# A change to a kernel

A Trainium2 kernel in raw Bass. Each change is traced through the code before it is run; then its result is given, and at the end why.

## The inputs

From the reference program:

~~~python
D_MODEL = 1024
BATCH = 1
SEQ = 512
DEPTH = 2
CHUNK = 64
N_EVEN = (DEPTH + 1) // 2
N_ODD = DEPTH // 2
D_MIX = D_MODEL
D_A = D_MIX // 2
A_HEADS = 8
A_HEAD_DIM = D_A // A_HEADS
A_CONV = 4
LRU_C = 8.0
D_B = D_MIX // 2
B_GROUPS = 8
B_GROUP_DIM = D_B // B_GROUPS
SGU_BLOCK = 128
N_HEADS = 16
HEAD_DIM = D_MODEL // N_HEADS
N_PREV_CHUNKS = 8
BAND = (N_PREV_CHUNKS + 1) * CHUNK
MAX_REL = 256
N_REL = 2 * MAX_REL + 1
D_FF = 2752
FFN_CONV = 3
EPS = 1e-6
NEG_INF = -1e30
kernel_name = "hybrid_rglru_sgu_bandattn_convffn"
~~~

The reference program's inputs, by name, type and shape:

~~~text
x: float32 [1, 512, 1024]
norm_ab: float32 [1, 1024]
w_in_ab: float32 [1, 1024, 2048]
lru_conv_w: float32 [1, 4, 512]
lru_conv_b: float32 [1, 512]
lru_gate_r_w: float32 [1, 8, 64, 64]
lru_gate_r_b: float32 [1, 512]
lru_gate_i_w: float32 [1, 8, 64, 64]
lru_gate_i_b: float32 [1, 512]
lru_lambda: float32 [1, 512]
sgu_ln_g: float32 [1, 512]
sgu_ln_b: float32 [1, 512]
sgu_w: float32 [1, 8, 128, 128]
sgu_b: float32 [1, 8, 128]
w_out_ab: float32 [1, 1024, 1024]
norm_attn: float32 [1, 1024]
w_qkv: float32 [1, 1024, 3072]
rel_bias: float32 [1, 16, 513]
w_o: float32 [1, 1024, 1024]
norm_ffn: float32 [2, 1024]
ffn_w_up: float32 [2, 1024, 5504]
ffn_conv_w: float32 [2, 3, 5504]
ffn_conv_b: float32 [2, 5504]
ffn_w_down: float32 [2, 2752, 1024]
norm_final: float32 [1024]
~~~

## The kernel

This version passes the check below. Parts that the changes do not touch are left out, as marked.

~~~python
from contextlib import ExitStack
import numpy as np
import concourse.bass as bass
from concourse import mybir
F32 = mybir.dt.float32
F32R = mybir.dt.float32r
ACT = mybir.ActivationFunctionType
ALU = mybir.AluOpType
P = 128
D = 1024
T = 512
KT = D // P
# ... lines 13 to 16 left out
D_A = 512
MT_A = D_A // P
# ... lines 19 to 25 left out
MASKED = 1e30
RAW = 6
RING = 3
UNIT = KT * P
FIRST = UNIT // 2
WARM_UP = 14
ROW = 2048
FIRST_TILES = [(unit, k) for unit in range(2) for k in range(KT)]
STAT_AT = 4
U_AX, U_BU = 0, 9
U_BV, U_GATES = [4, 5, 7, 8], 6
U_AG, U_SGU = [13, 14, 16, 17], 15
U_OUT = 18
U_UP = [U_OUT + KT, 0]
U_DOWN = [U_UP[0] + 2 * FF_PAIRS + 1, 0]
U_QKV = U_DOWN[0] + 3 * KT
U_WO = U_QKV + 3 * PAIRS
U_UP[1] = U_WO + KT
U_DOWN[1] = U_UP[1] + 2 * FF_PAIRS + 1
UNITS = U_DOWN[1] + 3 * KT
DOWN_KT = [8, 8, FF_KT - 16]
N_NORMS = 5
C_GAIN = 0
HALF = T // 2
OUT_POOL = 3
C_FFN = C_GAIN + N_NORMS * KT
FFN_COLS = FF_KT * 8
C_LRU = C_FFN + 2 * FFN_COLS
N_PARAMS = C_LRU + MT_A * 8
EXT = T + P
EXT_CLIP = T - MAX_REL - 1
STAT_BANK = 7
# ... lines 58 to 63 stand in the diff
SGU_BANKS = [4, 6, 7]
OUT_AHEAD = 2
UP_BANKS = [0, 1, 2, 5, 6, 7]
CONV_BANKS = [3, 4]
ATT_PROJ_BANKS = [0, 1]
SCORE_BANKS = [[2, 3], [4, 5], [6, 7]]
V_TAIL = 4
V_TAIL_FIRST = 6
FINAL_BANKS = [4, 5]
FINAL_STAT_BANKS = [7, 6]
V_BANK = 7
AV_BANKS = [2, 7]
RES_BANKS = [[6, 2] + [3, 4] * 3, [3, 4] * 4, [0, 1] + [3, 4] * 3, [3, 4] * 4]
Y_ORDER = [4, 5, 6, 7, 0, 1, 2, 3]
SCORE_GROUPS = [[(3, 0)], [(2, 0), (0, 384)], [(1, 0)]]
SCORE_STEPS = [(hh, i) for hh in range(2) for group in SCORE_GROUPS for i, _ in group]
P_OFF = [0, 128, 384, 768]
P_COLS = 1280
TR_GROUPS = [[(hh, i, j) for i, j in blocks] for hh in range(2)
             for blocks in ([(0, 0), (1, 0), (2, 0), (3, 0)], [(1, 1), (2, 1), (3, 1), (3, 3)])]
TR_GROUPS.append([(hh, i, 2) for hh in range(2) for i in (2, 3)])
TR_BANKS = [2, 4, 3, 5, 6]
TR_EACH = 1 + len(TR_GROUPS)
KEY_OFF = [0, 512, 1024, 896]
class Steps:
    def __init__(self, sem):
        self.sem, self.n, self.turn, self.per = sem, 0, None, 0
    def enter(self, turn, per):
        self.turn, self.per, self.at = turn, per, self.n
    def leave(self, turns):
        assert self.n - self.at == self.per, (self.n - self.at, self.per)
        self.n, self.turn = self.at + turns * self.per, None
    def value(self):
        return self.n if self.turn is None else self.turn * self.per + self.n
def trunk(nc, x_in, weights, params, rel_rev, ln_g, ln_b, sgu_b, out):
    ctx = ExitStack()
    with ctx:
        def persistent(name, shape, dt):
            return ctx.enter_context(nc.sbuf_tensor(name, shape, dt))
        def sem(name):
            return ctx.enter_context(nc.semaphore(name))
# ... lines 105 to 120 left out
        lru_rate = small[:, 18:22]
        ln_mv = small[:, 22:30].rearrange("p (n c) -> p n c", c=2)
        ln_var = small[:, 30:34]
        ln_rstd = small[:, 34:38]
        ln_tmp = small[:, 38:42]
# ... lines 126 to 131 left out
        lru_rate2 = small[:, 62:66]
# ... lines 133 to 136 left out
        with ExitStack() as phase:
# ... lines 138 to 144 left out
            mxh = mixer("mxh", [P, MT_A, T], F32R)
            mxl = mixer("mxl", [P, MT_A, T], F32R)
            axc = mixer("axc", [P, MT_A, T], F32)
            rec = mixer("rec", [P, MT_A, T], F32)
            vg = mixer("vg", [P, MT_A, T], F32)
            gu = mixer("gu", [P, T], F32)
            lng = mixer("lng", [P, D_A], F32)
            lnb = mixer("lnb", [P, D_A], F32)
# ... lines 153 to 172 left out
            kh = att_mem("kh", [P, T], F32R)
            kl = att_mem("kl", [P, T], F32R)
            vv = att_mem("vv", [P, 4, 2, P], F32R)
            pth = att_mem("pth", [P, 2, P_COLS], F32R)
            ptl = att_mem("ptl", [P, 2, P_COLS], F32R)
            p_sb = att_mem("p_sb", [P, 2, P_COLS], F32)
            q_sb = att_mem("q_sb", [P, T], F32)
            k_sb = att_mem("k_sb", [P, T], F32)
            v_sb = att_mem("v_sb", [P, T], F32)
            o_sb = att_mem("o_sb", [P, T], F32)
            bias = att_mem("bias", [P, 2, 2, T], F32)
        bank = [ctx.enter_context(nc.psum_tensor(f"bank{i}", [P, T], F32)) for i in range(8)]
        ext_d = nc.dram_tensor("ext_scratch", (HEADS, EXT), F32).ap()
        bias_d = nc.dram_tensor("bias_scratch", (HEADS, P, T), F32).ap()
        raw_in = [sem(f"raw_in{i}") for i in range(RAW)]
        x_in_sem = [sem(f"x_in{i}") for i in range(KT)]
        half_in = [sem(f"half_in{i}") for i in range(2)]
        half_hi, half_lo, warm_ready, lru_in = (sem(n) for n in ("half_hi", "half_lo", "warm_ready", "lru_in"))
        gains_in, rate_done = sem("gains_in"), sem("rate_done")
        par_in, rel_in, ext_out, bias_out = sem("par_in"), sem("rel_in"), sem("ext_out"), sem("bias_out")
        mask_out, ln_in, out_done = sem("mask_out"), sem("ln_in"), sem("out_done")
        bias_in = [sem(f"bias_in{i}") for i in range(2)]
        w_hi, w_lo, w_used = sem("w_hi"), sem("w_lo"), sem("w_used")
        x_ready, x_hi, x_lo, x_sq, x_acc = (sem(n) for n in ("x_ready", "x_hi", "x_lo", "x_sq", "x_acc"))
        stat_mm, root_done, col_done, spread_mm, rstd_done = (
            sem(n) for n in ("stat_mm", "root_done", "col_done", "spread_mm", "rstd_done"))
        dve_step, pool_step = sem("dve_step"), sem("pool_step")
        const_done, ident_done, maskt_done, ext_done = (
            sem(n) for n in ("const_done", "ident_done", "maskt_done", "ext_done"))
        lam_abs, lam_exp, ax_scaled, ax_tap, ax_conv, ax_hi, ax_lo = (
            sem(n) for n in ("lam_abs", "lam_exp", "ax_scaled", "ax_tap", "ax_conv", "ax_hi", "ax_lo"))
# ... lines 204 to 211 stand in the diff
        up_free, conv_done, silu_done, prod_done, act_hi, act_lo = (
            [sem(f"{n}{layer}") for layer in range(2)]
            for n in ("up_free", "conv_done", "silu_done", "prod_done", "act_hi", "act_lo"))
        qkv_out, qk_hi, qk_lo, score_mm, score_out, exp_done, p_norm = (
            sem(n) for n in ("qkv_out", "qk_hi", "qk_lo", "score_mm", "score_out", "exp_done", "p_norm"))
        ptr_mm, ptr_hi, ptr_lo, av_mm, o_half, o_sum, o_hi, o_lo, rsum_inv = (
            sem(n) for n in ("ptr_mm", "ptr_hi", "ptr_lo", "av_mm", "o_half", "o_sum", "o_hi", "o_lo", "rsum_inv"))
        final_mm, x_last, final_sq, out_dve, out_pool = (
            sem(n) for n in ("final_mm", "x_last", "final_sq", "out_dve", "out_pool"))
        def gain(norm, m):
            return par[:, bass.ds(m + (C_GAIN + norm * KT), 1)] if not isinstance(m, int) \
                else par[:, C_GAIN + norm * KT + m:C_GAIN + norm * KT + m + 1]
        def lru_par(m, k):
            return par[:, C_LRU + 8 * m + k:C_LRU + 8 * m + k + 1]
        def tile_of(buf, m):
            return buf[:, m] if isinstance(m, int) else buf[:, bass.ds(m, 1), :]
        def proj_bank(c, turn, which):
            if (c, turn, which) == (0, 0, 2):
                return V_BANK
            return ATT_PROJ_BANKS[(c + which) % 2]
        def score_bank(c, turn, g, hh):
            if (c, turn, g, hh) == (0, 0, 2, 1):
                return ATT_PROJ_BANKS[0]
            return SCORE_BANKS[g][hh]
        def transposed(buf, t):
            if t == TR_EACH - 1:
                return buf[:, :, 1024:1280]
            return buf[:, (t - 1) // 2, 512 * ((t - 1) % 2):512 * ((t - 1) % 2) + 512]
        def transposed_bank(t):
            src = bank[V_BANK if t == 0 else TR_BANKS[t - 1]][:]
            return src.rearrange("p (h n) -> p h n", h=2) if t == TR_EACH - 1 else src
        block = ctx.enter_context(nc.Block())
        @block.sync
        def _(sp):
# ... lines 246 to 270 left out
            sp.dma_start(lnb[:], bass.AP(ln_b.tensor, 0, [[0, P], [1, D_A]])).then_inc(ln_in, 16)
# ... lines 272 to 300 left out
        def _(pool):
            steps = Steps(pool_step)
            def link(ins):
                ins.then_inc(pool_step, 1)
                steps.n += 1
                pool.wait_ge(pool_step, steps.value())
            def split_lo(c, turn=0):
                pool.wait_ge(w_hi, c + 1 + RAW * turn)
                low, high = (w[:, c % RING].rearrange("p k c -> p (k c)") for w in (wl, wh))
                nc.gpsimd.tensor_tensor(low[:, 0:FIRST], raw[:, c % RAW, 0:FIRST], high[:, 0:FIRST], ALU.subtract)
                nc.gpsimd.tensor_tensor(low[:, FIRST:], raw[:, c % RAW, FIRST:], high[:, FIRST:],
                                        ALU.subtract).then_inc(w_lo, 1)
# ... lines 313 to 315 left out
            link(nc.gpsimd.memset(ident[:], 0.0))
            nc.gpsimd.affine_select(out=ident[:], in_=ident[:], compare_op=ALU.not_equal, fill=1.0, base=0,
                                    pattern=[[-1, P]], channel_multiplier=1).then_inc(ident_done, 1)
            for c in range(2):
                low, high = (w[:, c].rearrange("p k c -> p (k c)") for w in (wl, wh))
                pool.wait_ge(half_hi, c + 1)
                nc.gpsimd.tensor_tensor(low[:, 0:FIRST], raw[:, c, 0:FIRST], high[:, 0:FIRST], ALU.subtract
                                        ).then_inc(half_lo, 1)
                pool.wait_ge(w_hi, c + 1)
                nc.gpsimd.tensor_tensor(low[:, FIRST:], raw[:, c, FIRST:], high[:, FIRST:], ALU.subtract
                                        ).then_inc(w_lo, 1)
            def conv_lo(m):
                pool.wait_ge(ax_hi, m + 1)
                nc.gpsimd.tensor_tensor(mxl[:, m], axc[:, m], mxh[:, m], ALU.subtract).then_inc(ax_lo, 1)
            def v_split_lo(n):
                pool.wait_ge(v_hi, n + 1)
                nc.gpsimd.tensor_tensor(mxl[:, n], vg[:, n], mxh[:, n], ALU.subtract).then_inc(v_lo, 1)
            def y_split_lo(s):
                y = Y_ORDER[s]
                pool.wait_ge(y_hi, s + 1)
                nc.gpsimd.tensor_tensor(yl[:, y], (rec if y < MT_A else vg)[:, y % MT_A], yh[:, y],
                                        ALU.subtract).then_inc(y_lo, 1)
            split_lo(2)
            nc.gpsimd.memset(maskt[:], MASKED).then_inc(maskt_done, 1)
            for c in range(3, 6):
                split_lo(c)
            conv_lo(0)
            split_lo(6)
            for m in range(1, MT_A):
                conv_lo(m)
            for c in range(7, 13):
                split_lo(c)
            v_split_lo(0)
            split_lo(13)
            v_split_lo(1)
            pool.wait_ge(raw_in[U_SGU % RAW], 16 * (U_SGU // RAW + 1))
            pool.wait_ge(w_lo, 14)
            pool.wait_ge(v_lo, 2)
            nc.gpsimd.memset(raw[CHUNK:P, U_SGU % RAW].rearrange("p (g i) -> p g i", g=GROUPS)[:, :, 0:CHUNK],
# ... lines 355 to 362 stand in the diff
            y_split_lo(1)
            split_lo(17)
            y_split_lo(2)
            y_split_lo(3)
            split_lo(18)
            y_split_lo(4)
            y_split_lo(5)
            split_lo(19)
            y_split_lo(6)
            y_split_lo(7)
            split_lo(20)
            assert U_OUT == 3 * RAW
            for c in range(U_OUT + 3, 4 * RAW):
                split_lo(c)
            with pool.Fori(1, UNITS // RAW - 3) as turn:
                for c in range(3 * RAW, 4 * RAW):
                    split_lo(c, turn)
            pool.wait_ge(x_hi, 5 * KT - 1)
            for half in range(2):
                pool.wait_ge(rstd_done, 5 + half)
                cols = slice(HALF * half, HALF * half + HALF)
                for m in range(OUT_POOL):
                    nc.gpsimd.tensor_tensor(x[:, m, cols], x[:, m, cols], rstd[:, cols], ALU.mult).then_inc(out_pool, 1)
        @block.scalar
        def _(act):
            def split_hi(c, turn=0):
                if c >= UNITS:
                    return
                act.wait_ge(raw_in[c % RAW], 16 * (c // RAW + 1) + 16 * turn)
                if c == U_SGU:
                    act.wait_ge(sgu_masked, 1)
                if c >= RING:
                    act.wait_ge(w_used, c - (RING - 1) + RAW * turn)
                nc.scalar.activation(wh[:, c % RING].rearrange("p k c -> p (k c)"), raw[:, c % RAW],
                                     ACT.Copy).then_inc(w_hi, 1)
            def norm_hi(norm, m):
                nc.scalar.activation(tile_of(xh, m), tile_of(x, m), ACT.Copy, scale=gain(norm, m)).then_inc(x_hi, 1)
            def square_free(norm, m):
                act.wait_ge(x_acc, norm * KT + m - 1)
            def norm_square(norm, m, even):
                xm = tile_of(x, m)
                nc.scalar.activation(tile_of(sq, even) if isinstance(m, int) else sq[:, even:even + 1, :],
                                     xm, ACT.Square).then_inc(x_sq, 1)
            def norm_tile(norm, m, even):
                xm = tile_of(x, m)
                square_free(norm, m)
                if norm < 4:
                    norm_hi(norm, m)
                norm_square(norm, m, even)
                if norm == 4:
                    nc.scalar.activation(xm, xm, ACT.Copy, scale=gain(norm, m)).then_inc(x_hi, 1)
            def statistics(norm):
                act.wait_ge(stat_mm, norm + 1)
                nc.scalar.activation(root, bank[STAT_BANK][:, 0:4], ACT.Sqrt, bias=eps).then_inc(root_done, 1)
                act.wait_ge(spread_mm, norm + 1)
                nc.scalar.activation(rstd[:], bank[STAT_BANK][:], ACT.Copy).then_inc(rstd_done, 1)
            def preload(func, at=None):
                nc.scalar.activation(idle2 if at is None else idle_mix[:, at:at + 1], idle, func)
            def half_hi_part(c):
                act.wait_ge(half_in[c], 16)
                nc.scalar.activation(wh[:, c].rearrange("p k c -> p (k c)")[:, 0:FIRST], raw[:, c, 0:FIRST],
                                     ACT.Copy).then_inc(half_hi, 1)
            def other_half_hi(c):
                act.wait_ge(raw_in[c], 16)
                nc.scalar.activation(wh[:, c].rearrange("p k c -> p (k c)")[:, FIRST:], raw[:, c, FIRST:],
                                     ACT.Copy).then_inc(w_hi, 1)
            def first_hi(m):
                act.wait_ge(x_in_sem[m], 16)
                norm_hi(0, m)
# ... lines 432 to 444 stand in the diff
            other_half_hi(1)
            split_hi(2)
            for m in range(KT):
                if m >= 5:
                    act.wait_ge(x_acc, m - 3)
                dst = bank[SQUARE_BANKS[(m - 1) % 4]] if m else acc
                nc.scalar.activation(dst[:], x[:, m], ACT.Square).then_inc(x_sq, 1)
            split_hi(3)
            split_hi(4)
            statistics(0)
            def conv_tap(m):
                act.wait_ge(ax_scaled, m + 1)
                nc.scalar.activation(bank[MIX_BANKS[m]][:], axp[:, m % 2, 3:3 + T], ACT.Identity,
                                     scale=lru_par(m, 3), bias=lru_par(m, 4)).then_inc(ax_tap, 1)
            def conv_hi(m):
                act.wait_ge(ax_conv, m + 1)
                nc.scalar.activation(mxh[:, m], axc[:, m], ACT.Copy).then_inc(ax_hi, 1)
            conv_tap(0)
            conv_tap(1)
            split_hi(5)
            conv_hi(0)
            conv_tap(2)
            conv_hi(1)
            conv_tap(3)
            split_hi(6)
            conv_hi(2)
            conv_hi(3)
            split_hi(7)
            def sigmoids(m):
                for g in range(2):
                    item = 2 * m + g
                    if item < 2 * MT_A - 1:
                        act.wait_ge(gates_mm, item + 1)
                    else:
                        act.wait_ge(w_used, U_GATES + 1)
                    ps = bank[MIX_BANKS[item % 4]][:]
                    nc.scalar.activation(ps if g else rec[:, m], ps, ACT.Sigmoid,
                                         bias=lru_par(m, 5 + g)).then_inc(gate_sig, 1)
            def tanh_rate(m):
                act.wait_ge(gate_sig, 2 * m + 1)
                nc.scalar.activation(expm[:, m], rec[:, m], ACT.Tanh, scale=lru_rate[:, m:m + 1]).then_inc(tanh_done, 1)
            preload(ACT.Sigmoid, 2)
            sigmoids(0)
            sigmoids(1)
            act.wait_ge(rate_done, 1)
            tanh_rate(0)
            tanh_rate(1)
            split_hi(8)
            sigmoids(2)
            sigmoids(3)
            tanh_rate(2)
            tanh_rate(3)
            for m in range(MT_A):
                if m >= 2:
                    act.wait_ge(ix_done, m + 1)
                nc.scalar.activation(bank[DECAY_BANKS[m]][:], rec[:, m], ACT.Exp, scale=lru_rate2[:, m:m + 1]
                                     ).then_inc(decay2_done, 1)
            split_hi(9)
            for m in range(MT_A):
                nc.scalar.activation(decay[:, m], rec[:, m], ACT.Exp, scale=lru_rate[:, m:m + 1]).then_inc(decay_done, 1)
            split_hi(10)
            preload(ACT.Gelu_apprx_tanh, 3)
            for n in range(4):
                if n < 3:
                    act.wait_ge(bv_mm, n + 1)
                else:
                    act.wait_ge(w_used, U_BV[3] + 1)
                ps = bank[BV_BANKS[n]][:]
                nc.scalar.activation(ps, ps, ACT.Gelu_apprx_tanh, scale=rstd_col[:, n:n + 1]).then_inc(gelu_v, 1)
            split_hi(11)
            preload(ACT.Sqrt, 4)
            act.wait_ge(ln_var_done, 1)
            nc.scalar.activation(ln_rstd, ln_var, ACT.Sqrt).then_inc(ln_root, 1)
            for m in range(MT_A):
                if m == 0:
                    act.wait_ge(expm_done, MT_A)
                if m >= 2:
                    act.wait_ge(u_done, m - 1)
                nc.scalar.activation(bank[ROOT_BANKS[m % 2]][:], expm[:, m], ACT.Sqrt, scale=-1.0).then_inc(expm_root, 1)
# ... lines 524 to 530 stand in the diff
                nc.scalar.activation(ps if m < MT_A - 1 else gu[:], ps, ACT.Gelu_apprx_tanh).then_inc(gelu_u, 1)
            def gelu_gate(m):
                act.wait_ge(ag_scaled, m + 1)
                ps = bank[AG_BANKS[m]][:]
                nc.scalar.activation(ps, ps, ACT.Gelu_apprx_tanh).then_inc(gelu_g, 1)
            def split_y(s):
                act.wait_ge(y_prod, s + 1)
                src = rec if Y_ORDER[s] < MT_A else vg
                nc.scalar.activation(yh[:, Y_ORDER[s]], src[:, Y_ORDER[s] % MT_A], ACT.Copy).then_inc(y_hi, 1)
            v_split_hi(0)
            v_split_hi(1)
            split_hi(13)
            v_split_hi(2)
            v_split_hi(3)
            preload(ACT.Gelu_apprx_tanh, 5)
            gelu_up(0)
            gelu_up(1)
            split_hi(14)
            gelu_up(2)
            split_hi(U_SGU)
            gelu_up(3)
            gelu_gate(0)
            split_hi(16)
            split_y(0)
            split_y(1)
            split_hi(17)
            for s in range(2, 5):
                split_y(s)
            gelu_gate(1)
            split_hi(18)
            split_y(5)
            gelu_gate(2)
# ... lines 563 to 573 left out
            def ffn(layer):
                preload(ACT.Silu)
                base = U_UP[layer]
                def gate_up(j, turn):
# ... lines 578 to 582 left out
                    nc.scalar.activation(tile_of(ah, j + 3 * turn),
                                         bank[CONV_BANKS[1]][:].rearrange("p (a t) -> p a t", a=1),
                                         ACT.Copy).then_inc(act_hi[layer], 1)
# ... lines 586 to 592 left out
                nc.scalar.activation(ah[0:FF_TAIL, FF_PAIRS], cu[0:FF_TAIL], ACT.Copy).then_inc(act_hi[layer], 1)
# ... lines 594 to 609 left out
            preload(ACT.Exp)
# ... lines 611 to 617 left out
            def split_qk(c, turn, which):
                act.wait_ge(qkv_out, 3 * c + which + 1 + 6 * turn)
                nc.scalar.activation((kh if which else qh)[:], (k_sb if which else q_sb)[:],
                                     ACT.Copy).then_inc(qk_hi, 1)
            def exponentials(c, turn):
                for s, (hh, i) in enumerate(SCORE_STEPS):
                    act.wait_ge(score_out, 8 * c + s + 1 + 16 * turn)
                    blk = p_sb[:, hh, P_OFF[i]:P_OFF[i] + P * (i + 1)]
                    nc.scalar.activation(blk, blk, ACT.Exp, scale=-1.0, bias=neg_min[:, 4 * hh + i:4 * hh + i + 1],
                                         accum_out=psums[:, 4 * hh + i:4 * hh + i + 1]).then_inc(exp_done, 1)
            def split_transposed(c, turn, t):
# ... lines 629 to 631 left out
                if t == 0:
                    nc.scalar.activation(vv[:, :, :, 0:HD], transposed_bank(t).rearrange("p (j h d) -> p j h d", j=4, h=2),
                                         ACT.Copy).then_inc(ptr_hi, 1)
                    return
                nc.scalar.activation(transposed(pth, t), transposed_bank(t), ACT.Copy).then_inc(ptr_hi, 1)
            def half_o(c, turn, hh):
# ... lines 638 to 641 left out
                nc.scalar.activation(o_sb[half], bank[AV_BANKS[hh]][other, :], ACT.Copy).then_inc(o_half, 1)
            def split_o(c, turn):
                act.wait_ge(o_sum, 2 * c + 2 + 4 * turn)
                pair = c + 2 * turn
                if isinstance(turn, int):
                    nc.scalar.activation(oh[:, pair], o_sb[:], ACT.Copy).then_inc(o_hi, 1)
                else:
                    nc.scalar.activation(oh[:, bass.ds(pair, 1), :], o_sb[:].rearrange("p (a t) -> p a t", a=1),
                                         ACT.Copy).then_inc(o_hi, 1)
# ... lines 651 to 683 left out
            preload(ACT.Sqrt)
            act.wait_ge(x_acc, 5 * KT - 2)
            for half in range(2):
# ... lines 687 to 691 left out
                nc.scalar.activation(root[:, col2], stat[:, 0:2], ACT.Sqrt, bias=eps).then_inc(root_done, 1)
                act.wait_ge(spread_mm, 5 + half)
                nc.scalar.activation(rstd[:, cols], stat[:, 0:HALF], ACT.Copy).then_inc(rstd_done, 1)
        @block.vector
        def _(dve):
            steps = Steps(dve_step)
            def link(ins):
                ins.then_inc(dve_step, 1)
                steps.n += 1
                dve.wait_ge(dve_step, steps.value())
            stt = nc.vector.scalar_tensor_tensor
            tt = nc.vector.tensor_tensor
            ts = nc.vector.tensor_scalar
            def norm_lo(norm, m):
                dve.wait_ge(x_hi, norm * KT + m + 1)
                stt(tile_of(xl, m), tile_of(x, m), gain(norm, m), tile_of(xh, m),
                    ALU.mult, ALU.subtract).then_inc(x_lo, 1)
            def norm_add(norm, m, even):
                dve.wait_ge(x_sq, norm * KT + m + 1)
                if norm or m:
                    dve.wait_ge(x_acc, norm * KT + m)
                tt(acc[:], acc[:], sq[:, even], ALU.add).then_inc(x_acc, 1)
            def norm_tile(norm, m, even):
                if norm < 4:
                    norm_lo(norm, m)
                norm_add(norm, m, even)
            def inverse_root(stat, at):
                r, t = rstd_col[:, at], newt[:, at]
                link(nc.vector.reciprocal(r, root[:, at]))
                link(tt(t, r, r, ALU.mult))
                link(stt(t, stat, EPS, t, ALU.add, ALU.mult))
                link(ts(t, t, -0.5, 1.5, ALU.mult, ALU.add))
                tt(r, r, t, ALU.mult).then_inc(col_done, 1)
            def statistics(norm):
                dve.wait_ge(root_done, norm + 1)
                inverse_root(bank[STAT_BANK][:, 0:4], slice(0, 4))
                link(nc.vector.memset(acc[:], 0.0))
                dve.wait_ge(rstd_done, norm + 1)
# ... lines 730 to 752 stand in the diff
                dve.wait_ge(x_sq, m + 1)
                if m > 1:
                    dve.wait_ge(x_acc, m)
                tt(acc[:], acc[:], bank[SQUARE_BANKS[(m - 1) % 4]][:], ALU.add).then_inc(x_acc, 1 if m > 1 else 2)
            statistics(0)
            dve.wait_ge(par_in, 16)
            def conv_scale(m):
                dve.wait_ge(w_used, U_AX + m + 1)
                if m >= 2:
                    dve.wait_ge(ax_conv, m - 1)
                tt(axp[:, m % 2, A_CONV - 1:], bank[MIX_BANKS[m]][:], rstd[:], ALU.mult).then_inc(ax_scaled, 1)
            def conv_taps(m):
                ps, src = bank[MIX_BANKS[m]][:], axp[:, m % 2]
                dve.wait_ge(ax_tap, m + 1)
                link(stt(ps, src[:, 2:2 + T], lru_par(m, 2), ps, ALU.mult, ALU.add))
                link(stt(ps, src[:, 1:1 + T], lru_par(m, 1), ps, ALU.mult, ALU.add))
                stt(axc[:, m], src[:, 0:T], lru_par(m, 0), ps, ALU.mult, ALU.add).then_inc(ax_conv, 1)
            conv_scale(0)
            conv_scale(1)
            conv_taps(0)
            conv_scale(2)
            conv_taps(1)
# ... lines 775 to 781 stand in the diff
            for m in range(MT_A):
                gated_input(m)
            for m in range(MT_A):
                dve.wait_ge(tanh_done, m + 1)
                dve.wait_ge(decay2_done, m + 1)
                stt(expm[:, m], bank[DECAY_BANKS[m]][:], 1.0, expm[:, m], ALU.add, ALU.mult).then_inc(expm_done, 1)
            dve.wait_ge(rel_in, 16)
            link(ts(ext[:, 0:EXT_CLIP], relt[:, 0:1].to_broadcast([HEADS, EXT_CLIP]), -1.0, None, ALU.mult))
            ts(ext[:, EXT_CLIP:EXT], relt[:, 0:EXT - EXT_CLIP], -1.0, None, ALU.mult).then_inc(ext_done, 1)
            for n in range(4):
                dve.wait_ge(gelu_v, n + 1)
                link(nc.vector.bn_stats(bn6[:, n], bank[BV_BANKS[n]][:]))
                link(nc.vector.bn_aggr(ln_mv[:, n], bn6[:, n]))
            ts(ln_var, ln_mv[:, :, 1], EPS, None, ALU.add).then_inc(ln_var_done, 1)
            def scan_input(m):
                dve.wait_ge(expm_root, m + 1)
                tt(axc[:, m], bank[ROOT_BANKS[m % 2]][:], axc[:, m], ALU.mult).then_inc(u_done, 1)
            def recurrence(m):
                dve.wait_ge(decay_done, m + 1)
                dve.wait_ge(u_done, m + 1)
                link(nc.vector.tensor_tensor_scan(rec[:, m], decay[:, m], axc[:, m], 0.0, ALU.mult, ALU.add))
            dve.wait_ge(ln_root, 1)
            link(nc.vector.reciprocal(ln_rstd, ln_rstd))
            link(tt(ln_tmp, ln_rstd, ln_rstd, ALU.mult))
            link(tt(ln_tmp, ln_tmp, ln_var, ALU.mult))
            link(ts(ln_tmp, ln_tmp, -0.5, 1.5, ALU.mult, ALU.add))
            link(tt(ln_rstd, ln_rstd, ln_tmp, ALU.mult))
            for m in range(MT_A):
                scan_input(m)
            dve.wait_ge(ln_in, 16 * 4)
            for n in range(4):
# ... lines 813 to 823 stand in the diff
            recurrence(1)
            recurrence(2)
            scale_in_place(U_BU + 3, MIX_BANKS[3], bu_scaled)
            recurrence(3)
            scale_in_place(U_AG[0], AG_BANKS[0], ag_scaled)
            def gated_product(m):
                dve.wait_ge(gelu_g, m + 1)
                tt(rec[:, m], rec[:, m], bank[AG_BANKS[m]][:], ALU.mult).then_inc(y_prod, 1)
            for gp in range(GROUPS // 2):
                for half in range(2):
                    item = 2 * gp + half
                    if item < GROUPS - 1:
                        dve.wait_ge(sgu_mm, item + 1)
                    else:
                        dve.wait_ge(w_used, U_SGU + 1)
                    ps = bank[SGU_BANKS[item % 3]][:].rearrange("p (n g i) -> p n g i", n=2, g=2)
                    for g in range(2):
                        rows = slice(64 * g, 64 * g + 64)
                        ins = tt(vg[rows, gp, half * 256:half * 256 + 256].rearrange("p (n i) -> p n i", n=2),
                                 ps[rows, :, g, :], sgb[rows, gp:gp + 1, :].to_broadcast([64, 2, P]), ALU.add)
                        if g:
                            ins.then_inc(sgu_free, 1)
                        else:
                            ins.then_inc(dve_step, 1)
                            steps.n += 1
                dve.wait_ge(dve_step, steps.value())
                dve.wait_ge(sgu_free, 2 * gp + 2)
                dve.wait_ge(gelu_u, gp + 1)
                tt(vg[:, gp], vg[:, gp], bank[MIX_BANKS[gp]][:] if gp < MT_A - 1 else gu[:], ALU.mult).then_inc(y_prod, 1)
            gated_product(0)
            for m in range(1, MT_A):
                scale_in_place(U_AG[m], AG_BANKS[m], ag_scaled)
                gated_product(m)
            def residual_tiles(first_unit, stage):
                for m in range(KT):
                    dve.wait_ge(w_used, first_unit + m + 1)
                    tt(x[:, m], x[:, m], bank[RES_BANKS[stage][m]][:], ALU.add).then_inc(x_ready, 1)
                    norm_tile(stage + 1, m, m % 2)
                statistics(stage + 1)
            def ffn(layer):
                base = U_UP[layer]
                for b in ub:
                    link(nc.vector.memset(b[:, 0:2], 0.0))
                def conv(t, turn, u, c, at):
                    dve.wait_ge(w_used, base + t + 1 + RAW * turn)
                    tt(u[:, 2:], bank[UP_BANKS[t % 6]][:], rstd[:], ALU.mult).then_inc(up_free[layer], 1)
# ... lines 870 to 872 left out
                    link(ts(c[:], u[:, 2:2 + T], tap[2], tap[3], ALU.mult, ALU.add))
                    link(stt(c[:], u[:, 1:1 + T], tap[1], c[:], ALU.mult, ALU.add))
                    stt(c[:], u[:, 0:T], tap[0], c[:], ALU.mult, ALU.add).then_inc(conv_done[layer], 1)
                cols = C_FFN + layer * FFN_COLS
                with dve.Fori(0, FF_PAIRS // 3) as turn:
                    steps.enter(turn, 12)
                    for j in range(3):
# ... lines 880 to 884 left out
                        tt(up[:], cg[:], up[:], ALU.mult).then_inc(prod_done[layer], 1)
                        dve.wait_ge(act_hi[layer], j + 1 + 3 * turn)
                        pair = j + 3 * turn
                        tt(al[:, bass.ds(pair, 1), :], up[:].rearrange("p (a t) -> p a t", a=1),
                           ah[:, bass.ds(pair, 1), :], ALU.subtract).then_inc(act_lo[layer], 1)
# ... lines 890 to 893 left out
                link(nc.vector.tensor_copy(cu[0:FF_TAIL], cg[FF_TAIL:P]))
                dve.wait_ge(silu_done[layer], FF_KT)
                tt(cu[0:FF_TAIL], cg[0:FF_TAIL], cu[0:FF_TAIL], ALU.mult).then_inc(prod_done[layer], 1)
                dve.wait_ge(act_hi[layer], FF_KT)
                tt(ah[FF_TAIL:P, FF_PAIRS], cu[0:FF_TAIL], ah[0:FF_TAIL, FF_PAIRS],
                   ALU.subtract).then_inc(act_lo[layer], 1)
                stage = 1 + 2 * layer
                base_d = U_DOWN[layer]
                def down(mm, turn):
# ... lines 903 to 905 left out
                    ps = bank[RES_BANKS[stage][mm]][:]
                    tt(xm, xm, ps if isinstance(m, int) else ps.rearrange("p (a t) -> p a t", a=1),
                       ALU.add).then_inc(x_ready, 1)
# ... lines 909 to 918 left out
            def qkv_evacuate(c, turn, which):
                dve.wait_ge(w_used, U_QKV + 3 * c + which + 1 + RAW * turn)
                ps = bank[proj_bank(c, turn, which)]
                if which < 2 and (c >= 1 or not isinstance(turn, int)):
                    dve.wait_ge(qk_lo, 2 * c + which - 1 + 4 * turn)
                if which == 0:
                    stt(q_sb[:], ps[:], -(HD ** -0.5), rstd[:], ALU.mult, ALU.mult).then_inc(qkv_out, 1)
                else:
                    tt((k_sb, v_sb)[which - 1][:], ps[:], rstd[:], ALU.mult).then_inc(qkv_out, 1)
            def qk_split_lo(c, turn, which):
                dve.wait_ge(qk_hi, 2 * c + which + 1 + 4 * turn)
                hi, lo = (kh, kl) if which else (qh, ql)
                tt(lo[:], (k_sb if which else q_sb)[:], hi[:], ALU.subtract).then_inc(qk_lo, 1)
            def scores(c, turn, g, hh):
# ... lines 933 to 938 left out
                for i, col in SCORE_GROUPS[g]:
                    n = P * (i + 1)
                    nc.vector.tensor_tensor_reduce(
                        out=p_sb[:, hh, P_OFF[i]:P_OFF[i] + n],
                        in0=bank[score_bank(c, turn, g, hh)][:, col:col + n], in1=bias[:, c % 2, hh, T - n:T],
                        scale=1.0, scalar=3.0e38, op0=ALU.add, op1=ALU.min,
                        accum_out=neg_min[:, 4 * hh + i:4 * hh + i + 1]).then_inc(score_out, 1)
            def normalise(c, turn, hh):
                dve.wait_ge(exp_done, 8 * c + 4 * hh + 4 + 16 * turn)
                r = psums[:, 4 * hh:4 * hh + 4]
                nc.vector.reciprocal(r, r).then_inc(rsum_inv, 1)
                dve.wait_ge(rsum_inv, 2 * c + hh + 1 + 4 * turn)
                for h, i in SCORE_STEPS:
                    if h == hh:
                        blk = p_sb[:, hh, P_OFF[i]:P_OFF[i] + P * (i + 1)]
                        ts(blk, blk, psums[:, 4 * hh + i:4 * hh + i + 1], None, ALU.mult).then_inc(p_norm, 1)
            def transposed_split_lo(c, turn, t):
                dve.wait_ge(ptr_hi, TR_EACH * c + t + 1 + 2 * TR_EACH * turn)
                if t == 0:
                    tt(vv[:, :, :, HD:P], transposed_bank(t).rearrange("p (j h d) -> p j h d", j=4, h=2),
                       vv[:, :, :, 0:HD], ALU.subtract).then_inc(ptr_lo, 1)
                    return
                tt(transposed(ptl, t), transposed_bank(t), transposed(pth, t), ALU.subtract).then_inc(ptr_lo, 1)
            def o_add(c, turn, hh):
                dve.wait_ge(o_half, 2 * c + hh + 1 + 4 * turn)
                half = slice(HD * hh, HD * hh + HD)
                tt(o_sb[half], bank[AV_BANKS[hh]][half, :], o_sb[half], ALU.add).then_inc(o_sum, 1)
            def o_split_lo(c, turn):
                dve.wait_ge(o_hi, c + 1 + 2 * turn)
                pair = c + 2 * turn
                if isinstance(turn, int):
                    tt(ol[:, pair], o_sb[:], oh[:, pair], ALU.subtract).then_inc(o_lo, 1)
                else:
                    tt(ol[:, bass.ds(pair, 1), :], o_sb[:].rearrange("p (a t) -> p a t", a=1),
                       oh[:, bass.ds(pair, 1), :], ALU.subtract).then_inc(o_lo, 1)
# ... lines 974 to 1007 left out
            for half in range(2):
# ... lines 1009 to 1011 left out
                tt(last, last, bank[FINAL_BANKS[half]][:, 0:HALF], ALU.add).then_inc(x_last, 1)
# ... lines 1013 to 1017 left out
                for m in range(OUT_POOL, KT - 1):
                    tt(x[:, m, cols], x[:, m, cols], rstd[:, cols], ALU.mult).then_inc(out_dve, 1)
                stt(last, last, gain(4, KT - 1), rstd[:, cols], ALU.mult, ALU.mult).then_inc(out_dve, 1)
        @block.tensor
        def _(pe):
# ... lines 1023 to 1083 left out
            def v_tile(u, a):
# ... lines 1085 to 1089 left out
                for n in range(4):
                    ins = product(bank[BV_BANKS[n]][:], xh[:, k, P * n:P * n + P], xl[:, k, P * n:P * n + P], *wide,
                                  k == 0, k == KT - 1)
                    if k == KT - 1 and n < 3:
                        ins.then_inc(bv_mm, 1)
                if a == 1:
                    ins.then_inc(w_used, 1)
            def gate_items(ms):
                slot = U_GATES % RING
                for m in ms:
                    pe.wait_ge(ax_lo, m + 1)
                    for g in range(2):
                        item = 2 * m + g
                        if item < 4:
                            pe.wait_ge(ax_conv, item + 1)
                        else:
                            if g:
                                pe.wait_ge(ix_done, m - 1)
                            else:
                                pe.wait_ge(gate_sig, 2 * (m - 2) + 1)
                        k = g * MT_A + m
                        ins = product(bank[MIX_BANKS[item % 4]][:], wh[:, slot, k], wl[:, slot, k],
                                      mxh[:, m], mxl[:, m], True, True)
                        ins.then_inc(w_used if item == 2 * MT_A - 1 else gates_mm, 1)
            pe.wait_ge(rstd_done, 1)
            v_tile(0, 0)
            v_tile(0, 1)
            v_tile(1, 0)
            pe.wait_ge(w_lo, U_GATES + 1)
            gate_items([0, 1])
            v_tile(1, 1)
            gate_items([2, 3])
            for u in range(2, 4):
                v_tile(u, 0)
                v_tile(u, 1)
            pe.wait_ge(expm_done, 1)
            whole(U_BU, MIX_BANKS[0])
            pe.wait_ge(expm_done, 3)
            whole(U_BU + 1, MIX_BANKS[1])
            pe.wait_ge(u_done, 3)
            whole(U_BU + 2, MIX_BANKS[2])
            pe.wait_ge(u_done, 4)
            whole(U_BU + 3, MIX_BANKS[3])
            pe.wait_ge(ln_affine, 1)
            whole(U_AG[0], AG_BANKS[0])
            def mix_items(items):
                slot = U_SGU % RING
# ... lines 1137 to 1145 stand in the diff
                        ins = product(bank[SGU_BANKS[item % 3]][:, 256 * n:256 * n + 256],
                                      mxh[:, 2 * half + n, P * gp:P * gp + P], mxl[:, 2 * half + n, P * gp:P * gp + P],
                                      wh[:, slot, 2 * gp:2 * gp + 2].rearrange("p a b -> p (a b)"),
                                      wl[:, slot, 2 * gp:2 * gp + 2].rearrange("p a b -> p (a b)"), True, True)
                    ins.then_inc(w_used if item == GROUPS - 1 else sgu_mm, 1)
            pe.wait_ge(w_lo, U_SGU + 1)
            mix_items(range(3))
            pe.wait_ge(gelu_u, 4)
            tiles(bank[AG_BANKS[1]][:], U_AG[1], range(4), True, False, (xh, xl))
            mix_items(range(3, 6))
            tiles(bank[AG_BANKS[1]][:], U_AG[1], range(4, KT), False, True, (xh, xl)).then_inc(w_used, 1)
            mix_items(range(6, GROUPS))
            pe.wait_ge(y_prod, 1)
            whole(U_AG[2], AG_BANKS[2])
            pe.wait_ge(y_prod, 2)
            whole(U_AG[3], AG_BANKS[3])
            def residual_start(unit, banks, src, order, ready):
                for b in range(OUT_AHEAD):
                    pe.wait_ge(w_lo, unit + b + 1)
                    for n, k in enumerate(order[:-1]):
                        if b == 0:
                            ready(n)
                        tiles(bank[banks[b]][:], unit + b, [k], n == 0, False, src)
                ready(KT - 1)
                for b in range(OUT_AHEAD):
                    tiles(bank[banks[b]][:], unit + b, [order[-1]], False, True, src).then_inc(w_used, 1)
            def residual_rest(unit, stage, src, first):
                for m in range(first, KT):
                    if RES_BANKS[stage][m] == RES_BANKS[stage][m - 2]:
                        pe.wait_ge(x_ready, stage * KT + m - 1)
                    whole(unit + m, RES_BANKS[stage][m], src=src)
# ... lines 1177 to 1304 left out
            def next_pair(c, turn):
                first = (c, turn) == (0, 0)
                done, ahead = (V_TAIL_FIRST, KT - V_TAIL_FIRST) if first else (V_TAIL, 0)
                def fill(n):
# ... lines 1309 to 1314 left out
                    elif n == 1:
# ... lines 1316 to 1335 left out
            def last_pair(n):
# ... lines 1337 to 1341 left out
                elif n == 1:
# ... lines 1343 to 1417 left out
~~~

## The check

Each version is built for the chip and then run in the instruction-level simulator with its race detector on. The run must end, and the outputs must be finite and agree with the reference within bounds. A version can fail by a data race, a semaphore race, a deadlock, NaN or inf, wrong values, a read of memory that it has not written, or a refusal by the build. The simulator fills memory that was never written with NaN and refuses most reads of bytes that still belong to an earlier tile. The race detector takes semaphore waits and drains, with what follows from them, as order. Queue order serves between TensorE's matmuls and transposes, except in the row-tile case below; on another engine it does not order a compute instruction's write after an earlier compute instruction's read, whatever the distance. It also counts as data races, when nothing orders them, two engines on one PSUM bank and 32-partition quadrant, reads included; two matmuls from different row tiles of one tiling mode into one bank and quadrant; and two Pool instructions in which different Q7 cores both read or both write the same 16 partitions, the cores being counted from each operand's start partition. A wait on an engine's compute instruction covers its earlier compute instructions. Most reads of SBUF or PSUM bytes last written under another tensor's name are refused, padding included.

## Change 1, to the kernel above

~~~diff
--- before.py
+++ after.py
@@ -58,6 +58,7 @@
 MIX_BANKS = [0, 1, 2, 5]
 BV_BANKS = [3, 4, 6, 7]
 SQUARE_BANKS = [3, 4, 5, 6]
+LAM_BANK = 6
 DECAY_BANKS = [0, 2, 1, 5]
 ROOT_BANKS = [2, 5]
 AG_BANKS = [3, 5, 0, 1]
@@ -204,8 +205,8 @@
         gates_mm, gate_sig, ix_done, tanh_done, decay2_done, expm_done, expm_root, u_done, decay_done = (
             sem(n) for n in ("gates_mm", "gate_sig", "ix_done", "tanh_done", "decay2_done", "expm_done", "expm_root",
                              "u_done", "decay_done"))
-        bv_mm, gelu_v, ln_var_done, ln_root, ln_norm, ln_affine, v_hi, v_lo = (
-            sem(n) for n in ("bv_mm", "gelu_v", "ln_var_done", "ln_root", "ln_norm", "ln_affine", "v_hi", "v_lo"))
+        bv_mm, gelu_v, ln_var_done, ln_root, ln_norm, ln_affine, v_hi, v_lo, v_lo_dve = (
+            sem(n) for n in ("bv_mm", "gelu_v", "ln_var_done", "ln_root", "ln_norm", "ln_affine", "v_hi", "v_lo", "v_lo_dve"))
         bu_scaled, ag_scaled, sgu_masked, sgu_mm, sgu_free, gelu_u, gelu_g, y_prod, y_hi, y_lo = (
             sem(n) for n in ("bu_scaled", "ag_scaled", "sgu_masked", "sgu_mm", "sgu_free", "gelu_u", "gelu_g", "y_prod",
                              "y_hi", "y_lo"))
@@ -355,8 +356,6 @@
                              0.0).then_inc(sgu_masked, 1)
             pool.wait_ge(sgu_masked, 1)
             split_lo(14)
-            v_split_lo(2)
-            v_split_lo(3)
             split_lo(U_SGU)
             split_lo(16)
             y_split_lo(0)
@@ -432,13 +431,13 @@
             act.dma_start(par[:, C_LRU:], params[:, C_LRU:]).then_inc(lru_in, 16)
             act.wait_ge(const_done, 3)
             preload(ACT.Exp, 0)
+            act.wait_ge(lam_abs, 1)
+            nc.scalar.activation(ln_tmp, ln_var, ACT.Exp, scale=-1.0).then_inc(lam_exp, 1)
+            preload(ACT.Sqrt, 1)
             half_hi_part(0)
             act.wait_ge(gains_in, 16)
             first_hi(0)
-            act.wait_ge(lam_abs, 1)
-            nc.scalar.activation(ln_tmp, ln_var, ACT.Exp, scale=-1.0).then_inc(lam_exp, 1)
             other_half_hi(0)
-            preload(ACT.Sqrt, 1)
             for m in range(1, KT):
                 first_hi(m)
             half_hi_part(1)
@@ -524,7 +523,7 @@
             split_hi(12)
             def v_split_hi(n):
                 act.wait_ge(ln_affine, n + 1)
-                nc.scalar.activation(mxh[:, n], vg[:, n], ACT.Copy).then_inc(v_hi, 1)
+                nc.scalar.activation(mxh[:, n], vg[:, n] if n < 2 else bank[BV_BANKS[n]][:], ACT.Copy).then_inc(v_hi, 1)
             def gelu_up(m):
                 act.wait_ge(bu_scaled, m + 1)
                 ps = bank[MIX_BANKS[m]][:]
@@ -730,23 +729,23 @@
             nc.vector.memset(yh[:, 0].bitcast(F32), 0.0).then_inc(warm_ready, 1)
             link(nc.vector.memset(axp[:, :, 0:A_CONV - 1], 0.0))
             lam = par[:, C_LRU:C_LRU + 8 * MT_A].rearrange("p (m k) -> p m k", k=8)[:, :, 7]
+            num, den, ratio2, series = ln_tmp, ln_rstd, ln_var, bank[LAM_BANK][:, 0:4]
             dve.wait_ge(lru_in, 16)
             link(ts(lru_rate, lam, -1.0, None, ALU.mult))
             tt(ln_var, lam, lru_rate, ALU.max).then_inc(lam_abs, 1)
-            def decay_rate():
-                dve.wait_ge(lam_exp, 1)
-                link(ts(ln_var, ln_tmp, 2.0, None, ALU.add))
-                link(nc.vector.reciprocal(ln_var, ln_var))
-                link(tt(ln_tmp, ln_tmp, ln_var, ALU.mult))
-                link(tt(ln_var, ln_tmp, ln_tmp, ALU.mult))
-                link(ts(ln_rstd, ln_var, 1.0 / 17, None, ALU.mult))
-                for k in range(15, 2, -2):
-                    link(stt(ln_rstd, ln_rstd, 1.0 / k, ln_var, ALU.add, ALU.mult))
-                link(stt(ln_rstd, ln_rstd, 1.0, ln_tmp, ALU.add, ALU.mult))
-                link(ts(lru_rate, lru_rate, 0.0, None, ALU.max))
-                link(stt(lru_rate, ln_rstd, 2.0, lru_rate, ALU.mult, ALU.add))
-                link(ts(lru_rate, lru_rate, -8.0, None, ALU.mult))
-                ts(lru_rate2, lru_rate, 2.0, None, ALU.mult).then_inc(rate_done, 1)
+            dve.wait_ge(lam_exp, 1)
+            link(ts(den, num, 2.0, None, ALU.add))
+            link(nc.vector.reciprocal(den, den))
+            link(tt(num, num, den, ALU.mult))
+            link(tt(ratio2, num, num, ALU.mult))
+            link(ts(series, ratio2, 1.0 / 17, None, ALU.mult))
+            for k in range(15, 2, -2):
+                link(stt(series, series, 1.0 / k, ratio2, ALU.add, ALU.mult))
+            link(stt(series, series, 1.0, num, ALU.add, ALU.mult))
+            link(ts(lru_rate, lru_rate, 0.0, None, ALU.max))
+            link(stt(lru_rate, series, 2.0, lru_rate, ALU.mult, ALU.add))
+            link(ts(lru_rate, lru_rate, -8.0, None, ALU.mult))
+            ts(lru_rate2, lru_rate, 2.0, None, ALU.mult).then_inc(rate_done, 1)
             for m in range(KT):
                 norm_lo(0, m)
             for m in range(1, KT):
@@ -775,7 +774,6 @@
             conv_scale(3)
             conv_taps(2)
             conv_taps(3)
-            decay_rate()
             def gated_input(m):
                 dve.wait_ge(gate_sig, 2 * m + 2)
                 tt(axc[:, m], axc[:, m], bank[MIX_BANKS[(2 * m + 1) % 4]][:], ALU.mult).then_inc(ix_done, 1)
@@ -813,11 +811,16 @@
                 ps = bank[BV_BANKS[n]][:]
                 stt(ps, ps, ln_mv[:, n, 0:1], lng[:], ALU.subtract, ALU.mult).then_inc(ln_norm, 1)
                 dve.wait_ge(ln_norm, n + 1)
-                stt(vg[:, n], ps, ln_rstd[:, n:n + 1], lnb[:], ALU.mult, ALU.add).then_inc(ln_affine, 1)
+                stt(vg[:, n] if n < 2 else ps, ps, ln_rstd[:, n:n + 1], lnb[:], ALU.mult, ALU.add).then_inc(ln_affine, 1)
+            def v_split_lo(n):
+                dve.wait_ge(v_hi, n + 1)
+                tt(mxl[:, n], bank[BV_BANKS[n]][:], mxh[:, n], ALU.subtract).then_inc(v_lo_dve, 1)
             def scale_in_place(unit, b, done):
                 dve.wait_ge(w_used, unit + 1)
                 tt(bank[b][:], bank[b][:], rstd[:], ALU.mult).then_inc(done, 1)
             scale_in_place(U_BU, MIX_BANKS[0], bu_scaled)
+            v_split_lo(2)
+            v_split_lo(3)
             scale_in_place(U_BU + 1, MIX_BANKS[1], bu_scaled)
             recurrence(0)
             scale_in_place(U_BU + 2, MIX_BANKS[2], bu_scaled)
@@ -1137,9 +1140,11 @@
                 for item in items:
                     gp, half = item // 2, item % 2
                     if item < 2:
-                        pe.wait_ge(v_lo, 2 * half + 2)
-                    if item < 3:
-                        pe.wait_ge(ln_affine, item + 2)
+                        pe.wait_ge(v_lo_dve if half else v_lo, 2)
+                    if item == 0:
+                        pe.wait_ge(ln_affine, 2)
+                    elif item < 3:
+                        pe.wait_ge(v_lo_dve, item)
                     else:
                         pe.wait_ge(sgu_free, item - 2)
                     for n in range(2):
~~~

### Trace

1. The hunks, in order.
 - Constants: `LAM_BANK = 6` is new; bank 6 is also `SQUARE_BANKS[3]`, `BV_BANKS[2]` and `SGU_BANKS[1]`.
 - Semaphores: `v_lo_dve` is added.
 - Pool: `v_split_lo(2)` and `v_split_lo(3)` are removed.
 - Activation, start: the wait on `lam_abs`, the Exp of `ln_var` and the Sqrt preload move ahead of `half_hi_part(0)`.
 - Activation, `v_split_hi`: n of 2 and 3 read banks 6 and 7 instead of `vg`.
 - Vector, start: the `decay_rate` arithmetic moves before `norm_lo(0, m)`. Its names are `den = ln_rstd`, `num = ln_tmp`, `ratio2 = ln_var`, and `series` is bank 6, columns 0 to 3.
 - Vector: the late `decay_rate()` call is dropped.
 - Vector, layer norm: n of 2 and 3 stay in PSUM, and a Vector `v_split_lo` writes `mxl[:, 2]` and `mxl[:, 3]` after `scale_in_place(U_BU, ...)`.
 - TensorE: the waits in `mix_items` change.

2. Start-up progress. Is there a cycle between Activation and Vector? Activation issues the DMA that increments `lru_in` before `act.wait_ge(lam_abs, 1)`. Vector waits `lru_in` 16, computes `lru_rate`, then increments `lam_abs`. Activation runs the Exp and increments `lam_exp`, for which Vector waits. `const_done` 3 was already awaited in the old order. No cycle appears in these lines.

3. Values of the lambda chain. `den = num + 2`, then its reciprocal, `num = num * den`, `ratio2 = num * num`, `series = ratio2 / 17`. The loop takes k = 15, 13, ..., 3 and gives `(series + 1/k) * ratio2`. Then `(series + 1) * num` and `2 * series + max(-lam, 0)`. This is the former formula with renamed storage. Overwriting `ln_var` is ordered after the Exp that reads it, by `lam_exp`. Each step is linked, so each Vector read follows its write.

4. Operand legality. `series` is fp32 in PSUM. Each instruction has at most one PSUM tensor input (`series` with `ratio2`, `num` or `lru_rate`), which suits the Trainium skill's PSUM page, where one VectorE instruction may take only one tensor input from PSUM. Writes are 4 bytes wide. The first access to bank 6 columns 0 to 3 is the write from `ratio2`, so there is no uninitialised read.

5. Who else uses bank 6 at that time? The Activation square loop is:
 `dst = bank[SQUARE_BANKS[(m - 1) % 4]] if m else acc`
 The trips are: m = 0 to `acc`, m = 1 to bank 3, m = 2 to bank 4, m = 3 to bank 5, m = 4 to bank 6, m = 5 to bank 3, m = 7 to bank 5. So m = 4 writes all 512 columns of bank 6, including columns 0 to 3, on all quadrants.

6. Does Activation wait for the end of Vector's series before m = 4? The only accumulator wait in the loop is `if m >= 5: act.wait_ge(x_acc, m - 3)`. For m = 4 it is not executed. The queue before that instruction has these waits: `const_done` 3, `lam_abs` 1, `half_in[0]`, `gains_in`, `raw_in[0]`, `x_in_sem[1..7]`, `half_in[1]`, `raw_in[1]`, and in `split_hi(2)` `raw_in[2]` 16. `split_hi(2)` has c < RING, so it skips `w_used`. The `rate_done` wait comes much later, before `tanh_rate(0)`.

7. What does `lam_abs` cover? It is incremented by `tt(ln_var, lam, lru_rate, ALU.max)`, which precedes every access to `series`. Vector's first `series` write follows `lam_exp`, whose producer is an earlier Activation instruction. So both the square m = 4 and the series chain descend from that Exp, with no edge from chain to square. In the other direction, Vector waits on `x_sq` only after the chain, in the add loop, so the square is not ordered before the chain either.

8. Could a DMA wait carry the order? The waits are on the first loads of `x` and of raw slots 0 to 2. Slot reuse does not arise for these three first fills. The SP lines are left out, so a Vector-dependent gate there is not visible; nothing printed signals from within the chain except `dve_step` and `rate_done`. The printed waiters on `dve_step` are Vector's own.

9. The m >= 5 trips for contrast: m = 5 waits `x_acc` 2, posted by Vector's m = 1 add (increment 2), which stands after the chain in the queue and whose completion covers earlier instructions. That closes m = 5 to 7, all in banks 3 to 5. The only bank-6 square, m = 4, stays open.

10. Consequence on that bank. Vector has about a dozen linked small operations touching `series`; Activation's write to the same columns is unordered with them. The PSUM page treats two engines on one bank and quadrant as a collision, whatever the columns; here the bytes overlap too. Real timing may put the square later, since it follows many full-width activations and loads, but elapsed time is not an edge.

11. The v path, bank side. `BV_BANKS[2]` is 6 and `BV_BANKS[3]` is 7. `ln_affine` n + 1 orders Vector's in-place result before Activation's read. `v_hi` 3 and 4 order Activation's read before Vector's subtraction. Item 1 of the SGU writes bank 6 after `v_lo_dve` 2, and item 2 writes bank 7 after the same value. Item 0 writes bank 4 after `ln_affine` 2, which covers the affine read of bank 4. These waits close.

12. The v path, SBUF side. Item 0 reads `mxh`/`mxl` tiles 0 and 1 after Pool's `v_lo` 2; item 1 reads tiles 2 and 3 after `v_lo_dve` 2. Vector's write of `mxl[:, 2]` follows `w_used` 10, past the gate matmuls that read that tile; those waited on `ax_lo`, so Pool's former write is behind too. `vg[:, 2]` and `vg[:, 3]` are still written whole by the SGU additions (two row halves, two column halves) before their product.

13. Progress of the v path. Vector waits `v_hi` 3 between `bu_scaled` 1 and 2. Activation reaches it after `split_hi(13)`, which needs `w_used` 11, so unit 10 must finish. `whole(U_BU + 1, ...)` waits on `expm_done` 3, already posted, not on `bu_scaled`. Pool's `v_lo` 2 needs only tiles 0 and 1. `split_hi(14)` follows `gelu_up(1)`, reached after both Vector splits. No cycle is visible.

14. Weighing. Values, operands, the v path and progress close. The one open pair is Vector's `series` accesses against Activation's m = 4 square, both on bank 6. It is met in start-up, before any other changed region, and depends on missing order rather than on a particular schedule. The forecast is a data race on PSUM bank 6; the only reservation is the left-out SP lines.

Verdict before the run: it fails with a data race (chance of passing: 7 in 100).

### Result

The version failed with a data race.

~~~text
PsumBankConflict: PSUM bank conflict (core 0): Activation WRITE(bank6) and the earlier DVE READ(bank6) both use PSUM bank 6, partitions 0-31, and nothing orders them: the earlier instruction is DVE instruction #19 and engine Activation is only synchronized with DVE instructions through #4.
Prior Instruction I-1593 : DVE TensorScalarPtr wait:S[dve_step]>=16 out=[dt.float32@small_set+18:[[72, 128], [1, 4]]] in=[dt.float32@bank6_set:[[512, 128], [1, 4]], 2, dt.float32@small_set+18:[[72, 128], [1, 4]]] op0=AluOpType.mult reverse0=False op1=AluOpType.add reverse1=False apply_transpose=False is_tensor_scalar_addr=False is_scalar_tensor_tensor=True is_tensor_tensor_scan=False negate_second_output=False  update:S[dve_step]++1
Current Instruction I-393 : ACT Activation out=[dt.float32@bank6_set:[[512, 128], [1, 512]]] in=[dt.float32@x_set+2048:[[4096, 128], [1, 512]], 0, 1, 0] func=ActivationFunctionType.Square  update:S[x_sq]++1
~~~

## Trying a fix

Steps 5 to 7 found this fault: Activation I-393 is the m = 4 square, reading `x_set+2048`; DVE #19 (I-1593) is the final `series` read into `lru_rate`. `lam_abs` precedes the chain. The square needs a wait on `rate_done`, which keeps `series` in bank 6.

~~~diff
--- before.py
+++ after.py
@@ -445,4 +445,6 @@
             split_hi(2)
             for m in range(KT):
+                if m == 4:
+                    act.wait_ge(rate_done, 1)
                 if m >= 5:
                     act.wait_ge(x_acc, m - 3)
~~~

`rate_done` is posted by Vector's last operation of the chain, so the wait covers every `series` access before the square. Vector needs only `lru_in` and `lam_exp`, both supplied earlier, so no cycle arises; the later `rate_done` wait still passes. No count or space changes. The printed v path closes by its waits. The remaining risk is a second fault there, or in the left-out lines, which the early stop hid. Chance of passing: 90 in 100.

The patched version passed the check.

The run confirms that the fault is gone and that no second one shows in the simulator; the patched version was not run on a chip. The patch cures the race and keeps the change; it gives up the overlap of the m = 4 square with the chain. The m = 5 square and what queues behind it already waited for the chain, through `x_acc` 2. The forecast's "needs only `lru_in` and `lam_exp`" omits Vector's own `dve_step` waits. The v path was not tested alone.

## Why change 1 failed

The rule comes from the message and the check: two engines on one bank and quadrant need an order, reads included. The Trainium skill's PSUM page agrees: the chip neither arbitrates nor stalls, raises `PSUM_COLLISION`, and a colliding reader mostly gets wrong data; whether the two meet there was not tried. Before the change the series stood in SBUF, in `ln_rstd`, so the bank-6 square met no chain.

The trace in hindsight. The forecast was right, by the real cause. Steps 5 to 7 decided it.

Step 5's list of trips leaves out m = 6, which writes bank 4. Step 6 is incomplete where it says the queue "has these waits": `first_hi(0)` also waits `x_in_sem[0]`, which carries no Vector order. Step 10's "about a dozen linked small operations touching `series`" recounts to ten: one start, seven in the loop, one closing multiply, one read into `lru_rate`.

Step 4's "first access" rested on left-out TensorE lines. Step 8 leaves out the `gains_in` wait, which step 6 lists. Its doubt about the unseen SP lines is settled by the message, which finds no order past DVE #4. The v path of steps 11 to 13 is unchanged in the patched version, which passed.

To carry over. When a scratch value moves from SBUF into a PSUM bank, list every other engine's use of that bank near it, run index formulas such as `(m - 1) % 4` trip by trip, and check that each trip that lands on that bank and a shared quadrant is ordered with the scratch accesses, before or after them, by a wait or a chain of waits. Look above all at trips that a guard like `m >= 5` skips.
